# A change to a kernel

A Trainium2 kernel in Tile. Each change is traced through the code before it is run; then its result is given, and at the end why.

## The inputs

From the reference program:

~~~python
D_MODEL = 1024
BATCH = 1
SEQ = 512
DEPTH = 2
DEC_BATCH = 8
DEC_SEQ = 4
PAST_LEN = 4096
PAGE_SIZE = 128
N_META = 16
N_MIXERS = 2
N_GDN = (DEPTH + 1) // 2
N_RWKV = DEPTH // 2
GDN_HEADS = 8
GDN_DK = 128
GDN_DV = 128
GDN_QK = GDN_HEADS * GDN_DK
GDN_V = GDN_HEADS * GDN_DV
GDN_CONV = 4
GDN_CONV_DIM = 2 * GDN_QK + GDN_V
GDN_IN = GDN_CONV_DIM + GDN_V + 2 * GDN_HEADS
GDN_CHUNK = 64
RWKV_N = 64
RWKV_HEADS = D_MODEL // RWKV_N
DECAY_LORA = 64
AAA_LORA = 64
MV_LORA = 32
GATE_LORA = 160
D_FF = 2816
FFN_CONV = 3
RMS_EPS = 1e-6
L2_EPS = 1e-6
GN_EPS = 64e-5
kernel_name = 'hybrid_gdn_rwkv7_convffn_meta_step'
F32 = jnp.float32
_first_inputs = setup_inputs
_narrow_inputs = setup_inputs
~~~

The reference program's inputs, by name, type and shape:

~~~text
x_prompt: float32 [1, 512, 1024]
x_sample: float32 [8, 4, 1024]
state_gdn_S: float32 [1, 8, 8, 128, 128]
state_gdn_conv: float32 [1, 8, 3, 3072]
state_rwkv_S: float32 [1, 8, 16, 64, 64]
state_rwkv_shift: float32 [1, 8, 1024]
state_ffn_conv: float32 [2, 8, 2, 2816]
meta_tokens: float32 [16, 1024]
norm_mix: float32 [2, 1024]
norm_ffn: float32 [2, 1024]
norm_final: float32 [1024]
gdn_w_in: float32 [1, 1024, 4112]
gdn_conv_w: float32 [1, 4, 3072]
gdn_A_log: float32 [1, 8]
gdn_dt_bias: float32 [1, 8]
gdn_norm_w: float32 [1, 128]
gdn_w_out: float32 [1, 1024, 1024]
rwkv_mix: float32 [1, 6, 1024]
rwkv_wr: float32 [1, 1024, 1024]
rwkv_wk: float32 [1, 1024, 1024]
rwkv_wv: float32 [1, 1024, 1024]
rwkv_wo: float32 [1, 1024, 1024]
rwkv_w0: float32 [1, 1024]
rwkv_w1: float32 [1, 1024, 64]
rwkv_w2: float32 [1, 64, 1024]
rwkv_a0: float32 [1, 1024]
rwkv_a1: float32 [1, 1024, 64]
rwkv_a2: float32 [1, 64, 1024]
rwkv_g1: float32 [1, 1024, 160]
rwkv_g2: float32 [1, 160, 1024]
rwkv_k_k: float32 [1, 1024]
rwkv_k_a: float32 [1, 1024]
rwkv_r_k: float32 [1, 16, 64]
rwkv_ln_w: float32 [1, 1024]
rwkv_ln_b: float32 [1, 1024]
rwkv_v0: float32 [0, 1024]
rwkv_v1: float32 [0, 1024, 32]
rwkv_v2: float32 [0, 32, 1024]
ffn_w_up: float32 [2, 1024, 5632]
ffn_conv_w: float32 [2, 3, 2816]
ffn_w_down: float32 [2, 2816, 1024]
~~~

## The kernel

This version passes the check below. Parts that the changes do not touch are left out, as marked.

~~~python
import math
from contextlib import ExitStack
import numpy as np
import concourse.bass as bass
import concourse.tile as tile
from concourse import mybir
F32 = mybir.dt.float32
F32R = mybir.dt.float32r
I32 = mybir.dt.int32
AF = mybir.ActivationFunctionType
ALU = mybir.AluOpType
AX = mybir.AxisListType
PSUM = bass.MemoryType.PSUM
# ... lines 14 to 19 stand in the diff
KF = 22
NB = 8
class Env:
    invlag, invlag2, ls1, ls2 = 30.0, 40.0, 2.25, 2.0
    fair = 0
    d1, d2, d3, d4, a1 = 0.5, 0.5, 0.0, 0.0, 0
    def __init__(self, tc, stack, I, O):
        self.tc, self.nc, self.I, self.O = tc, tc.nc, I, O
        self.stack = stack
    def pool(self, name, bufs=1, space=None, stack=None):
        kw = {} if space is None else {"space": space}
        return (stack or self.stack).enter_context(self.tc.tile_pool(name=name, bufs=bufs, **kw))
def setup(E):
    nc = E.nc
    E.plan, E.ready = [], []
    E.const = E.pool("const")
    E.wp = E.pool("wp", WB)
    E.xp = E.pool("xp")
    E.pd = E.pool("pd", 2, PSUM)
    E.pv = E.const.tile([P, PV_N], F32, tag="pv", name="pv")
    nc.scalar.dma_start(out=E.pv, in_=E.I["pv"])
    E.cm = E.const.tile([P, CM_N], F32, tag="cm", name="cm")
    E.rest = E.const.tile([P, 48], F32, tag="rest", name="rest")
    nc.vector.tensor_scalar(E.rest, pvec(E, "mix", 0, 48), -1.0, 1.0, op0=ALU.mult, op1=ALU.add)
    E.ones = E.cm[:, CM["ones"]:CM["ones"] + P]
    E.ident = E.cm[:, CM["ident"]:CM["ident"] + P]
def pvec(E, name, j=0, n=1):
    return E.pv[:, PV[name] + j:PV[name] + j + n]
def load_piece(E, src, kt, M, lo_eng, R=P):
# ... lines 49 to 54 left out
    lo_eng.tensor_tensor(lo[:R, :kt, :M], raw[:R, :kt, :M], hi[:R, :kt, :M].bitcast(F32), op=ALU.subtract)
    return hi, lo
def load_stack(E, src, R, lo, tag):
# ... lines 58 to 62 left out
    nc.vector.tensor_tensor(hi[lo], raw[lo], hi[lo].bitcast(F32), op=ALU.subtract)
    return hi
def plan(E, src, kts, M=P, eng=None, R=P):
    k = 0
    for kt in kts:
        E.plan.append((src[:, k:k + kt, :], kt, M, eng or E.nc.vector, R))
        k += kt
def fetch(E):
    while len(E.ready) <= AHEAD and E.plan:
        a = E.plan.pop(0)
        E.ready.extend(a() if callable(a) else [load_piece(E, *a)])
def dense_g(E, kts, xs, split, M=P, hook=None, room=None):
    nc = E.nc
    ps = (room or E.pd).tile([P, 2, 512], F32, tag="pd", name="pd")
    halves = [(0, 0, split), (1, split, T)]
    K = sum(kts)
    k = 0
    for kt in kts:
        fetch(E)
        hi, lo = E.ready.pop(0)
        for kk in range(kt):
            xh, xl = xs[k]
            for w, x in ((hi, xh), (hi, xl), (lo, xh)):
                for b, c0, c1 in halves:
                    nc.tensor.matmul(ps[:M, b, :c1 - c0], lhsT=w[:, kk, :M], rhs=x[:, c0:c1],
                                     start=(k == 0 and w is hi and x is xh),
                                     stop=(k == K - 1 and w is lo))
            if hook is not None:
                hook(k)
            k += 1
            yield 0.715
    return ps
def dense_halves(E, kts, xs, split):
    nc = E.nc
    ps = E.pd.tile([P, 2, 512], F32, tag="pd", name="pd")
    w = []
    for kt in kts:
        fetch(E)
        hi, lo = E.ready.pop(0)
        w += [(hi[:, k, :], lo[:, k, :]) for k in range(kt)]
    for b, c0, c1 in ((0, 0, split), (1, split, T)):
        for k, ((hi, lo), (xh, xl)) in enumerate(zip(w, xs)):
            for i, (a, x) in enumerate(((hi, xh), (hi, xl), (lo, xh))):
                nc.tensor.matmul(ps[:, b, :c1 - c0], lhsT=a, rhs=x[:, c0:c1], start=(k == i == 0), stop=(k == len(xs) - 1 and i == 2))
    return ps
def dense(E, kts, xs, split, M=P, room=None):
    g = dense_g(E, kts, xs, split, M, None, room)
    while True:
        try:
            next(g)
        except StopIteration as e:
            return e.value
# ... lines 115 to 120 left out
    return E.xp.tile([P, KD, T], dtype, tag=f"big{ring}", name=name, bufs=2)
# ... lines 122 to 125 left out
def split_x(E, x, g, xh, xl):
    nc = E.nc
    if g is None:
        nc.scalar.activation(xh, x, AF.Copy)
        nc.vector.tensor_tensor(xl, x, xh.bitcast(F32), op=ALU.subtract)
    else:
        nc.scalar.activation(xh, x, AF.Copy, scale=g)
        nc.vector.scalar_tensor_tensor(xl, x, g, xh.bitcast(F32), op0=ALU.mult, op1=ALU.subtract)
class Norm:
    def __init__(self, E):
        self.E, self.n = E, 0
        self.acc = E.xp.tile([P, T], F32, tag="s", name="s", bufs=2)
    def add(self, x, tmp, spread=False):
        E, nc = self.E, self.E.nc
        if self.n == 0:
            sq = self.acc
        elif self.n < KD - 1:
            sq = tmp.tile([P, T], F32, tag="sq", name="sq")
        else:
            sq = self.last = E.xp.tile([P, T], F32, tag="s", name="sl", bufs=2)
        if spread and self.n % 2:
            nc.vector.tensor_tensor(sq, x, x, op=ALU.mult)
        else:
            nc.scalar.activation(sq, x, AF.Square)
        if 0 < self.n < KD - 1:
            nc.gpsimd.tensor_tensor(self.acc, self.acc, sq, op=ALU.add)
        self.n += 1
    def scale(self, bank):
        E, nc = self.E, self.E.nc
        ps = bank([8])
# ... lines 156 to 170 left out
def first_input(E):
    nc = E.nc
    with ExitStack() as st:
        tp = E.pool("x0", 2, stack=st)
        norm, pair = Norm(E), big_pair(E, "x", (0, 0))
        xs = [tp.tile([P, T], F32, tag="x", name="x", bufs=KD) for _ in range(KD)]
        for m in range(KD):
            nc.sync.dma_start(out=xs[m], in_=E.I["xT"][m])
            if m == 3:
                nc.sync.dma_start(out=E.cm, in_=E.I["cm"])
        for m in range(KD):
            split_x(E, xs[m], pvec(E, "norm_mix0", m), pair[0][:, m], pair[1][:, m])
            norm.add(xs[m], tp, True)
    return pair, norm
def plan_ffn(E, layer):
    for j in range(KF):
        plan(E, E.I["w_up"][layer, j], [KD])
        plan(E, E.I["w_up"][layer, KF + j], [KD])
    for m in range(KD):
        plan(E, E.I["w_down"][layer, m], [8, 8, 6])
def ffn(E, layer, xs, norm, ring, x_dram, sink):
    nc, I, O = E.nc, E.I, E.O
    with ExitStack() as st:
        ar = E.pool(f"ffn{layer}", 1, stack=st)
        tp = E.pool(f"ffnt{layer}", 2, stack=st)
        state = ar.tile([P, KF, 16], F32, tag="fst", name="fst")
        nc.sync.dma_start(out=state, in_=I["ffn_state"][layer])
# ... lines 198 to 201 left out
        for j in range(KF):
            ps = dense(E, [KD], xs, 296)
            if j == 0:
                s = norm.scale(bank)
# ... lines 206 to 216 left out
            wj = [pvec(E, f"ffn_conv{layer}", j * 3 + i) for i in range(3)]
# ... lines 218 to 225 left out
            ps = dense(E, [KD], xs, 280)
# ... lines 227 to 234 left out
            nc.vector.tensor_tensor(hl, h, hh.bitcast(F32), op=ALU.subtract)
            hs.append((hh, hl))
        nc.sync.dma_start(out=O["ffn_new"][layer], in_=news)
        for m in range(KD):
            xo = tp.tile([P, T], F32, tag="xo", name="xo")
            nc.sync.dma_start(out=xo, in_=x_dram[m])
            ps = dense(E, [8, 8, 6], hs, 280)
# ... lines 242 to 245 left out
def rsqrt(E, tp, out, x, shape, tag, rows=None):
# ... lines 247 to 249 left out
    if rows is not None:
# ... lines 251 to 258 left out
class Weave:
    def __init__(self, E, ls):
        self.tc, self.ls, self.fair = E.tc, ls, E.fair
        self.now, self.idle, self.slots, self.chains, self.banks = 0.0, 0.0, [], [], []
    def chain(self, g, delay=0.0, first=False, run=False, ahead=0):
        if run:
            delay += next(g)[1] * self.ls
        self.chains.insert(0 if first else len(self.chains), [g, self.now + delay, ahead])
    def step(self):
        self.banks = [t for t in self.banks if t > self.now]
        for c in sorted(self.chains, key=lambda c: c[1]) if self.fair else self.chains:
            if c[1] <= self.now and len(self.banks) <= 2:
# ... lines 271 to 280 left out
                if w is None:
# ... lines 282 to 287 left out
        while self.slots:
            gate, g = self.slots[0]
            if gate is not None:
                if not gate():
                    return False
                self.slots[0][0] = None
                if LOG:
                    print(f"{self.now:.0f} slot {g.__name__}")
# ... lines 296 to 298 left out
            except StopIteration:
                self.slots.pop(0)
        return False
    def run(self):
        while self.slots or self.chains:
# ... lines 304 to 308 left out
def tri_inverse(E, U, L, tmp, n, R, w=None):
    nc = E.nc
    nc.gpsimd.memset(L.rearrange("p a b -> p (a b)")[:n, 0:R * R:R + 1], -1.0)
    for i in range(R - 2, -1, -1):
        m = R - i
        c0 = i if w is None else 0
        k = m if w is None else w
        t = tmp[:n, :m * k].rearrange("p (a b) -> p a b", a=k)
# ... lines 317 to 319 left out
def plan_gdn(E):
    g = E.nc.gpsimd
    plan(E, E.I["w_ab"], [KD], 32)
    for m in (*range(8, 16), *range(8), *range(16, 32)):
        plan(E, E.I["w_in"][m], [KD], eng=None if m in (8, 9) else g)
    for m in range(KD):
        plan(E, E.I["gdn_out"][m], [KD])
def bank_of(pg):
    def bank(shape):
        t = pg.tile([P, 512], F32, tag="pg", name="pg")
# ... lines 330 to 337 left out
def gdn(E, xp, norm, x_dram, sink):
    nc, I, O = E.nc, E.I, E.O
    H = 8
    xs = tiles(xp)
    st = ExitStack()
    with st:
# ... lines 344 to 348 left out
        nc.sync.dma_start(out=gc, in_=I["gc"])
# ... lines 350 to 370 left out
        tp = E.pool("gdnt", 2, stack=stA)
        nc.gpsimd.memset(sq, 1.0)
        ps = dense(E, [KD], xs, 280, M=32)
        first = [dense(E, [KD], xs, 296)]
        s = norm.scale(bank_of(pq))
        first.append(dense(E, [KD], xs, 296, room=pe))
        ab = tp.tile([32, T], F32, tag="vT", name="ab")
        nc.vector.tensor_tensor(halves280(ab), ps[:32, :, :280], halves280(s[:32]), op=ALU.mult)
        W = Weave(E, E.ls1)
# ... lines 380 to 384 left out
        def gates():
# ... lines 386 to 393 left out
            nc.vector.tensor_tensor(g, abt[:, :, 0:8], pvec(E, "gdn_dt", 0, 8).unsqueeze(1).to_broadcast([P, 5, 8]), op=ALU.add)
            nc.scalar.activation(t1, g, AF.Abs)
            nc.scalar.activation(t1, t1, AF.Exp, scale=-1.0)
            nc.scalar.activation(beta, abt[:, :, 8:16], AF.Exp, scale=-1.0)
            ea = ar.tile([P, 8], F32, tag="ea", name="ea")
            nc.scalar.activation(ea, pvec(E, "gdn_A", 0, 8), AF.Exp)
            nc.vector.tensor_scalar(t2, t1, 1.0, None, op0=ALU.add)
            nc.scalar.activation(t3, t2, AF.Ln)
            nc.vector.scalar_tensor_tensor(t1, t2, -1.0, t1, op0=ALU.add, op1=ALU.subtract)
# ... lines 403 to 417 left out
            for i, e in ((0, eg), (1, esl)):
                nc.scalar.activation(e[:, 1:5, :], pq[:, i, 1:5, :], AF.Exp)
                nc.scalar.activation(e[:48, 0, :], pq[:48, i, 0, :], AF.Exp)
# ... lines 421 to 423 left out
            nc.scalar.activation(egl, pl, AF.Exp)
# ... lines 425 to 427 left out
            for h in range(H):
# ... lines 429 to 433 left out
                nc.scalar.activation(AQ[:, h, :, 1, :], pdm, AF.Exp)
# ... lines 435 to 443 left out
            nc.scalar.activation(AQ0[:, :, 1, :], pdm[:48], AF.Exp)
# ... lines 445 to 447 left out
        def conv_tile(m, out):
            conv_out(m, (yield from dense_g(E, [KD], xs, 296)), out)
        def conv_out(m, ps, out):
            stt = tp.tile([P, 8, 3], F32, tag="cst", name="cst")
            nc.sync.dma_start(out=stt, in_=I["gdn_state"][m])
# ... lines 453 to 465 left out
            cw = [pvec(E, "gdn_conv", m * 4 + i) for i in range(4)]
            ct = tp.tile([P, 584], F32, tag="ct", name="ct", bufs=1)
            nc.scalar.activation(cv, gp[:, 0:584], AF.Copy, scale=cw[0])
            nc.scalar.activation(ct, gp[:, 3:587], AF.Copy, scale=cw[3])
# ... lines 470 to 475 left out
        def slot_k(h):
            yield from conv_tile(8 + h, K[:, h, :])
            W.chain(ktokens(h), 5.0)
        def slot_q(h):
            yield from conv_tile(h, Q[:, h, :])
            W.chain(qtokens(h), 5.0)
# ... lines 482 to 492 left out
        def masked(X, h, i):
            while masks[0] <= h:
                yield None
            pa = bank([4, P])
            for c in range(4):
                o, n = col(1 + c)
                nc.tensor.matmul(pa[:, c, :], lhsT=K[:, h, o:o + n], rhs=X[:, h, o:o + n], start=True, stop=True)
            for c in range(4):
                a = AQ[:, h, c]
                nc.vector.scalar_tensor_tensor(a[:, i], pa[:, c], w[:, h, 1 + c:2 + c], a[:, 1], op0=ALU.mult, op1=ALU.mult)
            yield 0.9, 0.7, 1
            while masks[0] < 9:
                yield None
            pa = bank([48])
            nc.tensor.matmul(pa[:48], lhsT=K[:, h, 0:48], rhs=X[:, h, 0:48], start=True, stop=True)
            a = AQ0[:, h]
            nc.vector.scalar_tensor_tensor(a[:, i], pa[:48], w[:48, h, 0:1], a[:, 1], op0=ALU.mult, op1=ALU.mult)
            yield 0.1, 1.0, 1
        def ktokens(h):
            while not masks[0]:
# ... lines 513 to 539 left out
            if done[0] == 8:
# ... lines 541 to 543 left out
                W.chain(inverse(), 4.0)
        def qtokens(h):
            token_major(Q, h, 1)
            yield 0.5, 1.0, 2
            while done[0] <= h:
# ... lines 549 to 551 left out
        def inverse():
            Lt = ar.tile([P, 32, 32], F32, tag="zi", name="il", bufs=4)
            U = ar.tile([P, 32, 32], F32, tag="zi", name="iu", bufs=4)
            tmp = ar.tile([P, 1024], F32, tag="zi", name="it", bufs=4)
# ... lines 556 to 563 left out
            nc.sync.dma_start(out=U0, in_=I["ublk"])
            tri_inverse(E, U, Lt, tmp, P, 32)
            nc.sync.dma_start(out=UI.rearrange("j n i t -> (j n) i t"), in_=U)
            tri_inverse(E, U0, L0, tmp, 96, 16, 4)
# ... lines 568 to 577 left out
            for p in range(2):
                W.chain(merges(p))
        def merges(p):
# ... lines 581 to 595 left out
            for b0 in (0, 64):
# ... lines 597 to 600 left out
                nc.scalar.activation(Ap[r1, :, r2], pu[r1], AF.Copy, scale=-1.0)
                if b0 == 0:
# ... lines 603 to 605 left out
                    nc.scalar.activation(Tt[r2, :, 0:32], pt[r2], AF.Copy, scale=-1.0)
# ... lines 607 to 616 left out
            nc.scalar.activation(Ap[lo, :, up], pu[lo], AF.Copy, scale=-1.0)
            if p < 2:
                W.chain(merges(p + 2), 2.0)
            yield 0.95, 1.5, 1
        def slot_v(h):
            v = tp.tile([P, T], F32, tag="vT", name="vT")
            yield from conv_tile(16 + h, v)
            W.chain(vtokens(h, v), 5.0)
        def vtokens(h, v):
# ... lines 626 to 632 left out
            nc.scalar.activation(vtok0[:, h], p0[:48], AF.Copy, scale=nk[:48, h, 0:1])
            yield 0.5, 2.0, 2
        zs = []
        def slot_z(h):
            ps = yield from dense_g(E, [KD], xs, 280)
            if h % 2 == 0:
                zs.append(ar.tile([P, 2, T], F32, tag="zi", name="z", bufs=4))
# ... lines 640 to 642 left out
        for h in range(2):
            conv_out(8 + h, first[h], K[:, h, :])
        st0.close()
        bank = bank_of(E.pool("pg", 4, PSUM, stack=st))
        W.chain(gates(), 3.0)
        for h in range(2):
            W.chain(ktokens(h), 5.0)
        W.slots = [[None, f(h)] for f in (slot_k, slot_q, slot_v) for h in range(H)][2:]
        W.slots += [[None, slot_z(h)] for h in range(H)]
# ... lines 652 to 656 left out
        tp = E.pool("gdnr", 2, stack=stC)
# ... lines 658 to 669 left out
        nc.vector.tensor_tensor(ks0[r3], ktok0[r3], ks0[r3].bitcast(F32), op=ALU.subtract)
        ms = ar.tile([P, H, 5], F32, tag="ms", name="ms")
        nw = pvec(E, "gdn_norm", 0, 1)
# ... lines 673 to 677 left out
        def c0_load(h):
            S0s[h] = Xa[:, h % 4]
            nc.sync.dma_start(out=S0s[h], in_=I["gdn_S0"][h])
# ... lines 681 to 696 left out
        def c0_c(h):
# ... lines 698 to 704 left out
            nc.vector.tensor_tensor(ys[32:64], py[:32], ys[:32].bitcast(F32), op=ALU.subtract)
# ... lines 706 to 750 left out
        sg = samples()
        def finish(c, n, o, rows, tok):
# ... lines 753 to 756 left out
            eng = nc.vector if c == 4 else nc.gpsimd
            for hf in range(2):
                hs = slice(4 * hf, 4 * hf + 4)
                eng.tensor_tensor(tok[:, hs], tok[:, hs], rs[:rows, hs].unsqueeze(2).to_broadcast([rows, 4, P]), op=ALU.mult)
            for hf in range(2):
# ... lines 762 to 765 left out
                for p in range(2):
                    h = 4 * hf + 2 * p
                    nc.vector.scalar_tensor_tensor(K[:, h:h + 2, o:o + n], pt[:, 2 * p:2 * p + 2], nw,
# ... lines 769 to 774 left out
        for c in range(4):
# ... lines 776 to 780 left out
            for p in range(4):
# ... lines 782 to 791 left out
                next(sg, 0)
            for p in range(4):
# ... lines 794 to 798 left out
                next(sg, 0)
            for p in range(4):
# ... lines 801 to 812 left out
                next(sg, 0)
            if c:
                finish(c, P, col(c)[0], P, vtok[:, c - 1])
        for _ in sg:
# ... lines 817 to 826 left out
        tp = E.pool("gdno", 2, stack=st)
        ot = tiles(os_)
        for m in range(KD):
            xo = tp.tile([P, T], F32, tag="xo", name="xo")
            nc.sync.dma_start(out=xo, in_=x_dram[m])
            ps = dense_halves(E, [KD], ot, 280)
            nc.vector.tensor_tensor(halves280(xo), ps[:, :, :280], halves280(xo), op=ALU.add)
            sink(m, xo, tp)
KAP = math.exp(-0.5)
def plan_rwkv(E):
    g, I = E.nc.gpsimd, E.I
    for a in FIRST:
# ... lines 839 to 847 stand in the diff
    E.plan.append(lambda: [load_stack(E, I["w_g2b"], 96, slice(64, 96), "hi")])
    for i in range(2):
        for m in range(KD):
            plan(E, I["w_o"][m][:, 4 * i:4 * i + 4, :], [4])
def col64(c):
    return (0, 48) if c == 0 else (48 + 64 * (c - 1), 64)
def tri_inplace(E, X, tmp, n, R):
    nc = E.nc
    nc.gpsimd.memset(X.rearrange("p a b -> p (a b)")[:n, 0:R * R:R + 1], 1.0)
    N = tmp.shape[1]
    for i in range(R - 2, -1, -1):
        m = R - 1 - i
        step = min(m, N // m)
        for c1 in range(R, i + 1, -step):
            c0 = max(c1 - step, i + 1)
            m1, k = c1 - i - 1, c1 - c0
            t = tmp[:n, :m1 * k].rearrange("p (a b) -> p a b", a=k)
            nc.vector.tensor_tensor(t.rearrange("p n j -> p j n"), X[:n, i + 1:c1, c0:c1],
                                    X[:n, i, i + 1:c1].unsqueeze(2).to_broadcast([n, m1, k]), op=ALU.mult)
# ... lines 867 to 870 left out
def first_lora(E, name, parts):
    nc = E.nc
    M = parts[-1][1]
    raw, hi, lo = [E.wp.tile([P, KD, P], t, tag=g, name=g)[:, :, :M] for g, t in (("raw", F32), ("hi", F32R), ("lo", F32R))]
    nc.scalar.dma_start(out=raw, in_=E.I[name])
    for a, b, j, i in parts:
        mix = (E.rest if i == 0 else pvec(E, "mix", 0, 48))[:, 8 * j:8 * j + 8]
        nc.gpsimd.tensor_tensor(raw[:, :, a:b], raw[:, :, a:b], mix.unsqueeze(2).to_broadcast([P, KD, b - a]), op=ALU.mult)
    nc.scalar.activation(hi, raw, AF.Copy)
    nc.vector.tensor_tensor(lo, raw, hi.bitcast(F32), op=ALU.subtract)
    if name == "w_g1b":
        E.g1b = raw[:, :, 32:]
    return hi, lo
def rwkv(E, xp, norm, x_dram, sink):
    nc, I, O = E.nc, E.I, E.O
    st = ExitStack()
    with st:
        ar = E.pool("rw", 1, stack=st)
        dp = E.pool("rwd", 1, DRAM, stack=st)
        pg = E.pool("pr", 4, PSUM, stack=st)
        bank = bank_of(pg)
        KR = ar.tile([P, KD, 9, 2, 64], F32, tag="KR", name="KR")
        KB = ar.tile([P, KD, 9, 2, 64], F32, tag="KB", name="KB")
        for t in (KR, KB):
            for i in range(2):
                nc.gpsimd.memset(t[:, :, 0, i, 48:64], 0.0)
        el = ar.tile([P, KD, 17], F32, tag="el", name="el")
        ssq = ar.tile([P, 9, 16], F32, tag="ssq", name="ssq")
        nw = ar.tile([P, 9, 16], F32, tag="nw", name="nw")
        rc = ar.tile([P, RC_N], F32, tag="rc", name="rc")
        nc.sync.dma_start(out=rc, in_=I["rc"])
# ... lines 902 to 910 left out
        UI = dp.tile([2, 2, 8, 8, 32, 32], F32, tag="UI", name="UI")
        LI0 = dp.tile([2, 3, 8, 16, 16], F32, tag="LI0", name="LI0")
        UI0 = dp.tile([2, 3, 8, 16, 16], F32, tag="UI0", name="UI0")
        x2 = dp.tile([KD, P, T], F32, tag="x2", name="x2")
        W = Weave(E, E.ls2)
        B = {}
        up, dn = slice(64, 128), slice(0, 64)
        stT = ExitStack()
        tp = E.pool("rwt", 2, stack=stT)
        reset = tp.tile([P, 576], F32, tag="reset", name="reset", bufs=1)
        nc.sync.dma_start(out=reset, in_=I["reset"])
# ... lines 922 to 931 stand in the diff
        s = norm.scale(bank)
        def scaled(tag, ps, r=slice(0, P), bufs=2):
            n = r.stop - r.start
            t = tp.tile([P, 576], F32, tag=tag, name="lora", bufs=bufs)[:n, :T]
            nc.vector.tensor_tensor(halves280(t), ps[r, :, :280], halves280(s[:n]), op=ALU.mult)
            return t
        la, lg = scaled("sq", pa), scaled("th", pg, bufs=1)
        ps = dense(E, [KD], xs, 280, M=64)
        pz = bank([8])[:32]
        for k in range(KD):
            nc.tensor.matmul(pz, lhsT=E.g1b[:, k, :], rhs=shift[:, k, 0:8], start=(k == 0), stop=(k == KD - 1))
        lc, t = scaled("sg", ps, slice(0, 32), 1), scaled("sq", ps, slice(32, 64))
        nc.vector.tensor_copy(t[:, 3:28:4], pz[:, 1:8])
        nc.vector.tensor_tensor(lc[:, 0:1], lc[:, 0:1], pz[:, 0:1], op=ALU.add)
        nc.gpsimd.memset(t[:, 31:32], 0.0)
        nc.vector.tensor_tensor(lc[:, 1:], lc[:, 1:], t[:, :T - 1], op=ALU.add)
        def to_gate(t, i):
            n = t.shape[0]
            nc.scalar.activation(t, t, AF.Sigmoid)
            nc.sync.dma_start(out=gd[:n, i], in_=t)
        to_gate(lc, 1)
# ... lines 953 to 959 stand in the diff
            nc.vector.tensor_tensor(t[:, 0:1], t[:, 0:1], ps[:, 1, 279:280], op=ALU.add)
            nc.vector.tensor_tensor(t[:, 1:], t[:, 1:], l[:, :T - 1], op=ALU.add)
        before(la, pa, "sq", 2)
        th = [tp.tile([P, 576], F32R, tag=g, name=g, bufs=1)[:, :T] for g in ("tha", "dc")]
        tl = tp.tile([P, T], F32R, tag="thl", name="thl", bufs=1)
        for i, r in enumerate((dn, up)):
            nc.scalar.activation(th[i][r], la[r], AF.Copy if i == 0 else AF.Tanh)
            if i:
                nc.scalar.activation(la[r], la[r], AF.Tanh)
            nc.vector.tensor_tensor(tl[r], la[r], th[i][r].bitcast(F32), op=ALU.subtract)
            nc.scalar.activation(th[i][(up, dn)[i]], la[r], AF.Copy)
        XX, H = big(E, F32, "XX", 0), big(E, F32, "H", 1)
        for m in range(KD):
            nc.sync.dma_start(out=H[:, m], in_=x_dram[m])
            nc.vector.scalar_tensor_tensor(H[:, m], H[:, m], pvec(E, "norm_mix1", m), s, op0=ALU.mult, op1=ALU.mult)
            eng = nc.gpsimd if m % 2 else nc.vector
            eng.tensor_tensor(XX[:, m, 1:], H[:, m, :T - 1], H[:, m, 1:], op=ALU.subtract)
            nc.vector.tensor_tensor(XX[:, m, 0:33:4], shift[:, m], H[:, m, 0:33:4], op=ALU.subtract)
        nc.gpsimd.tensor_copy(shn[:, :, 0:8], H[:, :, 3:32:4])
        nc.gpsimd.tensor_copy(shn[:, :, 8], H[:, :, T - 1])
        nc.sync.dma_start(out=O["rwkv_sh"], in_=shn)
        def produce(j, k):
            t = tp.tile([P, T], F32, tag="mixed", name="mixed")
            nc.vector.scalar_tensor_tensor(t, XX[:, k], pvec(E, "mix", 8 * j + k), H[:, k], op0=ALU.mult, op1=ALU.add)
            nc.scalar.activation(xh[:, k], t, AF.Copy)
            eng = nc.gpsimd if k % 2 else nc.vector
            eng.tensor_tensor(xl[:, k], t, xh[:, k].bitcast(F32), op=ALU.subtract)
        while True:
            try:
                next(pg)
            except StopIteration as e:
                pg = e.value
                break
        before(lg, pg, "sq", 2)
        to_gate(lg, 0)
        def making(j):
            return lambda k: produce(j, k)
        def slot(evac, M=P, hook=None, split=280):
            ps = yield from dense_g(E, [KD], xs, split, M, hook)
            evac(ps[:, :, :280] if split == 280 else ps)
        def pieces(ps, t):
            f = ps.rearrange("p a b -> p (a b)")[:, 48:976].rearrange("p (a b) -> p a b", b=464)[:, :, :256]
            return ((ps[:, 0, :48], t[:, 0, :48]),
                    (f.rearrange("p a (b c) -> p a b c", c=64), t[:, 1:9].rearrange("p (a b) c -> p a b c", a=2)))
# ... lines 1004 to 1020 stand in the diff
                        nc.tensor.matmul(bs[b], lhsT=w[r, m, :], rhs=x[r, c0:c1], start=(x is not tl), stop=(x is tl))
                then(m, bs)
                yield 0.47, E.d4, 2
        def sigmoids(t, bs, bias):
            for a, b in ((bs[0][:, :48], t[:, 0, :48]), (bs[0][:, 48:], t[:, 1:5, :]), (bs[1], t[:, 5:9, :])):
# ... lines 1026 to 1071 stand in the diff
                        else:
                            nc.vector.scalar_tensor_tensor(b, a, sc, b, op0=ALU.mult, op1=ALU.mult)
                W.chain(sums(m, sq), 2.0)
            return f
        def sums(m, sq):
            pt = bank([9, 2])
            for c in range(9):
                o, n = col64(c)
                nc.tensor.matmul(pt[64:128, c, :], lhsT=sq[:, o:o + 64], rhs=blk2, start=True, stop=True)
            nc.vector.tensor_copy(ssq[64:128, :, 2 * m:2 * m + 2], pt[64:128])
            if m % 4 == 3:
                hs = slice(2 * m - 6, 2 * m + 2)
                q = ssq[64:128, :, hs]
                nc.vector.tensor_scalar(q, q, 1e-6, None, op0=ALU.add)
# ... lines 1086 to 1093 stand in the diff
        def chunks4(x):
            return x[:, :4096].rearrange("p (c h i t) -> p c h i t", c=4, h=8, i=2)
        def after_keys():
            stT.close()
            ap = E.pool("rwa", 1, stack=stA)
            xx = XX.rearrange("p k t -> p (k t)")
            B["lo"] = [chunks4(xx), None]
            A58 = ap.tile([P, 4096], F32, tag="A58", name="A")
            B["hi"] = [chunks4(A58), None]
            B["scr"] = [xx, A58]
            a0 = ap.tile([P, 2, 8, 48], F32, tag="A0", name="A0")
            A0[0] = (a0[:, 0], a0[:, 1])
            B["TY"] = ap.tile([P, 16, 32], F32, tag="TY", name="TY")
            B["prod"] = ap.tile([P, T], F32, tag="prod", name="prod")
            B["ks"] = ap.tile([P, 512], F32, tag="ks", name="ks")
            W.chain(rec(0), ahead=E.a1)
            W.chain(all_products(0))
            W.chain(ktokens(0))
            yield 0, 0, 0
# ... lines 1113 to 1122 left out
        def products(G, c):
            o, n = col64(c)
            pa = [bank([4, 2, 64]) for hh in range(2)]
            for u in range(4):
                for hh in range(2):
                    r = slice(64 * hh, 64 * hh + 64)
                    nc.tensor.matmul(pa[hh][:, u], lhsT=KB[r, 4 * G + u, c], rhs=KR[r, 4 * G + u, c], start=True, stop=True)
            for hh in range(2):
                if c == 0:
                    for i in range(2):
                        nc.vector.tensor_tensor(A0[G][i][:, hh::2], pa[hh][:, :, i, :n],
                                                mask0[:, i].unsqueeze(1).to_broadcast([P, 4, n]), op=ALU.mult)
                else:
                    nc.vector.tensor_tensor(A[G][c][:, hh::2], pa[hh],
                                            mask.rearrange("p (a b) -> p a b", a=2).unsqueeze(1).to_broadcast([P, 4, 2, n]), op=ALU.mult)
            L = A0[G][1][up] if c == 0 else A[G][c][up, :, 1, :]
            nc.gpsimd.tensor_tensor(L, L, ssq[up, c, 8 * G:8 * G + 8].unsqueeze(2).to_broadcast([64, 8, n]), op=ALU.mult)
            yield 1.72, E.d1, 2
        def to_inverse(G, c, L):
            if c == 0:
                for j in range(3):
                    r = slice(16 * j, 16 * j + 16)
                    nc.sync.dma_start(out=LI0[G, j].rearrange("h i t -> i h t"), in_=L[r, :, r])
                W.chain(inverse0(G), 3.0)
            else:
                for j in range(2):
                    r = slice(32 * j, 32 * j + 32)
                    nc.sync.dma_start(out=LI[G, j, c - 1].rearrange("h i t -> i h t"), in_=L[r, :, r])
# ... lines 1151 to 1156 stand in the diff
                for u in range(4):
                    for hh in range(2):
                        r = slice(64 * hh, 64 * hh + 64)
                        nc.tensor.matmul(pa[hh][up, u, :n], lhsT=KB[r, 4 * G + u, c, 1, :], rhs=KR[r, 4 * G + u, c, 1, :n], start=True, stop=True)
                L = E.xp.tile([P, T], F32, tag="s", name="L", bufs=2)[up, :512].rearrange("p (h t) -> p h t", h=8)[:, :, :n]
                mk = mask0[up, 1] if c == 0 else mask[up, 64:128]
                for hh in range(2):
                    nc.vector.tensor_tensor(L[:, hh::2], pa[hh][up, :, :n], mk.unsqueeze(1).to_broadcast([64, 4, n]), op=ALU.mult)
                nc.gpsimd.tensor_tensor(L, L, ssq[up, c, 8 * G:8 * G + 8].unsqueeze(2).to_broadcast([64, 8, n]), op=ALU.mult)
                to_inverse(G, c, L)
                yield 0.9, E.d2, 2
        prod_done, merged = [False, False], [set(), set()]
        def inverse(G):
            X, tmp = B["X"], B["tmp"]
            nc.sync.dma_start(out=X, in_=LI[G].rearrange("j c h i t -> (j c h) i t"))
            for _ in tri_inplace(E, X, tmp, P, 32):
# ... lines 1173 to 1175 left out
            while not prod_done[G]:
# ... lines 1177 to 1182 left out
            W.chain(merge(G, 0), first=True)
        def inverse0(G):
            X = B["X"].rearrange("p a b -> p (a b)")[:24, :256].rearrange("p (a b) -> p a b", a=16)
            nc.sync.dma_start(out=X, in_=LI0[G].rearrange("j h i t -> (j h) i t"))
            for _ in tri_inplace(E, X, B["tmp"], 24, 16):
# ... lines 1188 to 1190 left out
            while not prod_done[G]:
# ... lines 1192 to 1196 left out
        def merge(G, q):
# ... lines 1198 to 1210 left out
            nc.scalar.activation(Ac[r1, :, 1, 32:64], pu[r1], AF.Copy, scale=-1.0)
            yield 1.0, 0.5, 1
            merged[G].update((2 * q + 1, 2 * q + 2))
            if q < 3:
                W.chain(merge(G, q + 1), first=True)
        def ktokens(G):
            hp = slice(4 * G, 4 * G + 4)
            for c in range(9):
                pt = bank([4, P])
                kc = KB[:, hp, c].rearrange("p k i t -> p k (i t)")
                if c:
                    ks = B["ks"].rearrange("p (a b) -> p a b", a=4)
                    nc.gpsimd.tensor_tensor(ks, kc, el[:, hp, 8 + c:9 + c].to_broadcast([P, 4, P]), op=ALU.mult)
# ... lines 1224 to 1232 left out
            if G == 0:
                W.chain(ktokens(1))
        ktdone = [False, False]
        v = H
        def ev_v(m):
            def f(ps):
                nc.scalar.activation(halves280(v[:, m]), ps, AF.Copy)
                W.chain(vtokens(m), 2.0)
            return f
        def vtokens(m):
# ... lines 1243 to 1255 left out
            while plock:
                yield None
            plock.append(1)
            prod = B["prod"]
            nc.gpsimd.tensor_tensor(prod[:, :48], KR[:, m, 0, 0, :48], KB[:, m, 0, 0, :48], op=ALU.mult)
            nc.gpsimd.tensor_tensor(prod[:, 48:].rearrange("p (a b) -> p a b", b=64), KR[:, m, 1:9, 0, :], KB[:, m, 1:9, 0, :], op=ALU.mult)
            brk = ar.tile([P, P], F32, tag="brk", name="brk")
            nc.vector.tensor_scalar(brk, blk, pvec(E, "rw_rk", m), None, op0=ALU.mult)
# ... lines 1264 to 1272 left out
        zdone, plock = set(), []
        kbf = KB.rearrange("p k c i t -> p (k c i t)")
        G1 = kbf[:, 4608:4608 + KD * T].rearrange("p (k t) -> p k t", k=KD)
        gated, pending = [], []
        def gates():
            fetch(E)
            pieces = [E.ready.pop(0)]
            fetch(E)
            pieces.append(E.ready.pop(0))
            for b in range(2):
# ... lines 1283 to 1292 left out
                nc.vector.tensor_tensor(gl[:, 0], g0[:, 0], gh[:, 0].bitcast(F32), op=ALU.subtract)
                nc.vector.tensor_tensor(gh[r, 1], g0[r, 1], gh[r, 1].bitcast(F32), op=ALU.subtract)
                (hi, lo), w1 = pieces
                for m in range(KD):
                    ps = bank([280])
                    for w, x in ((hi, gh), (hi, gl), (lo, gh)):
                        nc.tensor.matmul(ps, lhsT=w[:, m, :], rhs=x[:, 0], start=(w is hi and x is gh), stop=False)
                    nc.tensor.matmul(ps, lhsT=w1[:96, m, :], rhs=gh[:96, 1], start=False, stop=True)
                    nc.scalar.activation(G1[:, m, hc], ps, AF.Copy, scale=pvec(E, "rw_lnw", m))
                    nc.vector.scalar_tensor_tensor(v[:, m, hc], v[:, m, hc], pvec(E, "rw_lnb", m), ps, op0=ALU.add, op1=ALU.mult)
                    yield 0.47
            gated.append(1)
# ... lines 1305 to 1311 left out
        def evac_SA(dst, ps, r, c, h0, n):
            nc.vector.tensor_tensor(dst.rearrange("p a (u d) -> p (a u) d", u=2), ps.rearrange("p a (u d) -> p (a u) d", u=2),
                                    nw[r, c, h0:h0 + n].unsqueeze(2).to_broadcast([r.stop - r.start, n, 64]), op=ALU.mult)
        def rec(G):
# ... lines 1316 to 1319 left out
            def scaled_S(e):
                nc.gpsimd.tensor_tensor(Se, S, el[:, hp, e:e + 1].to_broadcast([P, 4, P]), op=ALU.mult)
            while not (0 in merged[G] and ktdone[G] and zdone >= set(range(4 * G, 4 * G + 4))):
# ... lines 1323 to 1328 left out
            if G == 1:
                W.chain(samples(1))
# ... lines 1331 to 1344 left out
            while ylock[0]:
# ... lines 1346 to 1352 left out
            for r in (dn, up):
                nc.vector.tensor_tensor(S[r, :, r], ps[r, :, r], el[r, hp, 8:9].to_broadcast([64, 4, 64]), op=ALU.mult)
# ... lines 1355 to 1357 left out
            W.chain(outnorm(G, Y[0], a, 32, 16, KR[:, hp, 0, 0, 32:48], Y[1].rearrange("p a (u d) -> p a u d", u=2), 0), run=True)
            yield 1.3, 0.8, 2
            for c in range(1, 9):
                while c not in merged[G]:
# ... lines 1362 to 1364 left out
                for p in range(4):
                    nc.tensor.matmul(ps1[:, p, :], lhsT=KR[:, 4 * G + p, c].rearrange("p a b -> p (a b)"), rhs=S[:, p, :], start=(p == 0), stop=False)
# ... lines 1367 to 1377 left out
                while c % 2 and ylock[i]:
# ... lines 1379 to 1396 left out
                if c % 2 == 0:
                    o = col64(c - 1)[0]
                    W.chain(outnorm(G, Y[i], slice(0, P), o, P, KR[:, hp, c - 1:c + 1, 0, :], KR[:, hp, c - 1:c + 1, 0, :], i), run=True)
                if c == 4 and G == 0:
                    W.chain(samples(0))
            for hh, r in enumerate((dn, up)):
                nc.sync.dma_start(out=O["rwkv_Sp"][hp, hh].rearrange("p k d -> k p d"), in_=S[r, :, r])
            if G == 0:
                W.chain(rec(1), first=True, ahead=E.a1)
        def outnorm(G, Yt, r, o, n, t, room, lock):
# ... lines 1407 to 1411 left out
            nc.gpsimd.tensor_tensor(y, y, mu[r].unsqueeze(2).to_broadcast([n, 8, 64]), op=ALU.subtract)
# ... lines 1413 to 1430 left out
            else:
                nc.scalar.activation(t, py, AF.Copy)
                pending.append(lambda: finish(t))
            if lock is not None:
# ... lines 1435 to 1437 left out
        def samples(G):
# ... lines 1439 to 1449 left out
            def load(p):
                for r in (dn, up):
                    nc.sync.dma_start(out=S0b[r, :, r], in_=I["rwkv_S0"][p, r])
                nc.sync.dma_start(out=S0, in_=I["rwkv_S0"][p])
# ... lines 1454 to 1459 left out
            for q in range(4):
                p = 4 * G + q
                load(p)
                for i in range(2):
                    x = KR[:, p, 0, i, 0:32].rearrange("p (b t) -> p b t", t=4)
# ... lines 1465 to 1493 left out
                nc.gpsimd.tensor_tensor(S0, S0, el[:, p, 0:8].unsqueeze(2).to_broadcast([P, 8, 64]), op=ALU.mult)
                nc.sync.dma_start(out=O["rwkv_Ss"][p], in_=S0)
                yield 0.86, 0.5, 1
            W.chain(outnorm(G, ys, a, 0, 32, KR[:, 4 * G:4 * G + 4, 0, 0, 0:32],
# ... lines 1498 to 1502 left out
        def out_half():
            ot = split_half(0, big(E, F32R, "osA", 0))
            for m in range(KD):
                ps = yield from dense_g(E, [4], ot, 280)
                t = E.xp.tile([P, T], F32, tag="s", name="xs", bufs=2)
                nc.scalar.activation(halves280(t), ps[:, :, :280], AF.Copy)
                nc.sync.dma_start(out=x2[m], in_=t)
        def products2():
            second_room()
            for w in all_products(1):
                yield w[0]
        def seconds():
            for i, (r, f) in enumerate(((dn, ev_a), (up, ev_w))):
# ... lines 1516 to 1523 stand in the diff
        W.run()
        assert normed == [6, 6]
        stA.close()
        tp = E.pool("rwo", 2, stack=st)
        ot = split_half(1, big(E, F32R, "osB", 1))
        for m in range(KD):
            xo = tp.tile([P, T], F32, tag="xo", name="xo")
            xa = tp.tile([P, T], F32, tag="xa", name="xa")
            nc.sync.dma_start(out=xo, in_=x_dram[m])
            nc.sync.dma_start(out=xa, in_=x2[m])
            nc.gpsimd.tensor_tensor(xo, xo, xa, op=ALU.add)
            ps = dense(E, [4], ot, 280)
# ... lines 1536 to 1539 left out
def layout():
    global PV_N, CM_N, RC_N, GC_N
    n = 0
    for name, w in (("eps", 1), ("norm_mix0", 8), ("norm_mix1", 8), ("norm_ffn0", 8), ("norm_ffn1", 8), ("norm_final", 8),
                    ("ffn_conv0", 66), ("ffn_conv1", 66), ("gdn_conv", 96), ("gdn_dt", 8), ("gdn_A", 8), ("gdn_norm", 1),
                    ("mix", 48), ("rw_w0", 8), ("rw_a0", 8), ("rw_kk", 8), ("rw_ka", 8), ("rw_rk", 8),
# ... lines 1546 to 1569 left out
def tile_w(W):
    K, M = W.shape
    return np.ascontiguousarray(W.reshape(K // P, P, M // P, P).transpose(2, 1, 0, 3))
def prep(a):
# ... lines 1574 to 1592 left out
    for n, k in (("rw_w0", "rwkv_w0"), ("rw_a0", "rwkv_a0"), ("rw_kk", "rwkv_k_k"), ("rw_ka", "rwkv_k_a"),
# ... lines 1594 to 1656 left out
def body(nc, tc, I, O):
    with ExitStack() as st:
        E = Env(tc, st, I, O)
# ... lines 1660 to 1666 left out
        def to_pair(pair, norm, gain, dram):
            def sink(m, x, tp):
                nc.sync.dma_start(out=dram[m], in_=x)
                norm.add(x, tp)
                split_x(E, x, pvec(E, gain, m), pair[0][:, m], pair[1][:, m])
            return sink
        def to_tile(t, norm, gain, dram):
            def sink(m, x, tp):
                if dram is not None:
                    nc.sync.dma_start(out=dram[m], in_=x)
                norm.add(x, tp)
                nc.scalar.activation(t[:, m], x, AF.Copy, scale=pvec(E, gain, m))
# ... lines 1679 to 1681 left out
        def then(make, ring, gain, dram):
            def sink(m, x, tp):
                if m == 0:
                    n = Norm(E)
                    if make is big_pair:
# ... lines 1687 to 1694 left out
        gdn(E, p0, n0, I["xT"], then(big_pair, (0, 1), "norm_ffn0", res[0]))
# ... lines 1696 to 1699 left out
        s = later["n"].scale(bank_of(E.pool("pf", 3, PSUM)))
        tp = E.pool("fin", 3)
        for m in range(KD):
            y = tp.tile([P, T], F32, tag="y", name="y")
            eng = nc.gpsimd if m % 3 == 2 else nc.vector
            eng.tensor_tensor(y, x[:, m], s, op=ALU.mult)
            nc.sync.dma_start(out=O["y"][m], in_=y)
def kernel(**inputs):
# ... lines 1708 to 1711 left out
    I = {k: nc.dram_tensor(k, v.shape, F32, kind="ExternalInput").ap() for k, v in arrays.items()}
    O = {k: nc.dram_tensor("out_" + k, v, F32, kind="ExternalOutput").ap() for k, v in OUTS.items()}
    with tile.TileContext(nc, schedule_with_timeline_sim=True) as tc:
        body(nc, tc, I, O)
# ... lines 1716 to 1720 left out
    sh = r["rwkv_sh"].transpose(1, 0, 2).reshape(1024, 9)
    fn = r["ffn_new"].transpose(0, 2, 1, 3).reshape(2, KF * P, 18)
    return (c(y[48:])[None], c(y[:32]).reshape(8, 4, 1024),
            c(r["gdn_Sp"])[None, None], c(cv[:, 24:].T)[None, None],
            c(r["rwkv_Sp"].reshape(16, 64, 64).transpose(0, 2, 1))[None, None], c(sh[:, 8])[None, None],
# ... lines 1726 to 1728 left out
            c(sh[:, :8].T)[None], c(fn[:, :, :16].reshape(2, KF * P, 8, 2).transpose(0, 2, 3, 1)))
~~~

## The check

Each version is built for the chip and then run in the instruction-level simulator with its race detector on. The run must end, and the outputs must be finite and agree with the reference within bounds. A version can fail by a data race, a semaphore race, a deadlock, NaN or inf, wrong values, a read of memory that it has not written, or a refusal by the build. The simulator fills memory that was never written with NaN and refuses most reads of bytes that still belong to an earlier tile. Tile gives a tile its slot at its first write; tiles of one tag take their slots in the order in which the code first writes them, while other ready work may be reordered; a deadlock over slots is found when the kernel is built.

## Change 1, to the kernel above

~~~diff
--- before.py
+++ after.py
@@ -14,6 +14,7 @@
 DRAM = bass.MemoryType.DRAM
 P = 128
 AHEAD, WB = 1, 2
+NRAW = 4
 T = 560
 NS = 32
 KD = 8
@@ -839,9 +840,7 @@
         E.plan.append(lambda a=a: [first_lora(E, *a)])
     E.plan.append(lambda: [load_stack(E, I["w_a2"], P, slice(64, 128), "hi")])
     E.plan.append(lambda: [load_stack(E, I["w_w2"], P, slice(0, 64), "lo")])
-    for m in range(KD):
-        plan(E, I["w_r"][m], [KD], eng=g)
-    for n in ("w_k", "w_v"):
+    for n in ("w_k", "w_r", "w_v"):
         for m in range(KD):
             plan(E, I[n][m], [KD], eng=g)
     plan(E, I["w_g2a"], [KD], eng=g)
@@ -922,10 +921,10 @@
         shift = tp.tile([P, KD, 9], F32, tag="shift", name="shift", bufs=1)
         nc.gpsimd.memset(shift[:, :, 8:9], 0.0)
         nc.sync.dma_start(out=shift[:, :, 0:8], in_=I["rwkv_shift"])
-        sh = [tp.tile([P, KD, 9], F32R, tag=f"sh{i}", name="sh", bufs=1) for i in range(2)]
+        sh = [x.rearrange("p a b -> p (a b)")[:, :72].rearrange("p (a b) -> p a b", b=9).bitcast(F32R) for x in (ssq, nw)]
         nc.scalar.activation(sh[0], shift, AF.Copy)
         nc.vector.tensor_tensor(sh[1], shift, sh[0].bitcast(F32), op=ALU.subtract)
-        shn = tp.tile([P, KD, 9], F32, tag="shn", name="shn", bufs=1)
+        shn = el[:, :, 0:9]
         xs = tiles(xp)
         xh, xl = xp
         pa, pg = [dense(E, [KD], xs, 280) for _ in range(2)]
@@ -953,7 +952,7 @@
         for x, y in zip(xp, sh):
             nc.gpsimd.tensor_copy(x[:, :, 3:32:4], y[:, :, 1:9])
             nc.gpsimd.tensor_copy(x[:, :, T - 1:T], y[:, :, 0:1])
-        pa, pg = dense(E, [KD], xs, 280), dense_g(E, [KD], xs, 280, hook=lambda k: produce(0, k))
+        pa, pg = dense(E, [KD], xs, 280), dense_g(E, [KD], xs, 280, hook=lambda k: produce(2, k))
         def before(t, ps, tag, n):
             l = scaled(tag, ps, bufs=n)
             nc.scalar.activation(l[:, 3:32:4], ps[:, 0, 3:32:4], AF.Copy)
@@ -1004,17 +1003,14 @@
         def ev_r(m):
             def f(ps):
                 for a, b in pieces(ps, KR[:, m, :, 0, :]):
-                    if m < 4:
-                        nc.vector.tensor_copy(b, a)
-                    else:
-                        nc.vector.tensor_tensor(b, a, b, op=ALU.mult)
-                if m == 3:
-                    assert decayed
-                    for k in range(4):
-                        decays(k)
+                    nc.vector.tensor_tensor(b, a, b, op=ALU.mult)
+                if m == KD - 1:
+                    W.chain(after_keys(), first=True)
             return f
         def second(i, rows, w, then):
-            for m in range(KD):
+            for m in (range(KD) if i == 0 else (*range(NRAW, KD), *range(NRAW))):
+                while i and m < NRAW and m not in raws:
+                    yield None
                 bs = [bank([304]), bank([256])]
                 for x, r in ((th[i], slice(0, P)), (tl, rows)):
                     for b, c0, c1 in ((0, 0, 304), (1, 304, T)):
@@ -1026,46 +1022,58 @@
                 nc.scalar.activation(b, a if len(b.shape) == 2 else a.rearrange("p (a b) -> p a b", b=64), AF.Sigmoid, bias=bias)
         def ev_a(m, bs):
             sigmoids(KB[:, m, :, 1, :], bs, pvec(E, "rw_a0", m))
-        decayed = []
+        decayed, raws, sgs = set(), set(), {}
+        def tmp(tag):
+            return tp.tile([P, 9, 64], F32, tag=tag, name=tag, bufs=1)
         def ev_w(m, bs):
-            sigmoids(KB[:, m, :, 0, :], bs, pvec(E, "rw_w0", m))
-            if m == KD - 1:
-                for k in range(4, KD):
-                    decays(k)
-                decayed.append(1)
+            sgs[m] = tmp(("sg", "th")[m % 2])
+            if m < 2:
+                nc.gpsimd.memset(sgs[m][:, 0, 48:64], 0.0)
+            sigmoids(sgs[m], bs, pvec(E, "rw_w0", m))
+            decays(m)
         B["X"] = ar.tile([P, 32, 32], F32, tag="X", name="X")
         B["tmp"] = ar.tile([P, 384], F32, tag="tri", name="tri")
         ka1 = ar.tile([P, KD], F32, tag="ka1", name="ka1")
         nc.vector.tensor_scalar(ka1, pvec(E, "rw_ka", 0, KD), -1.0, 1.0, op0=ALU.mult, op1=ALU.add)
         def decays(m):
-            def tmp(tag, bufs):
-                return tp.tile([P, 9, 64], F32, tag=tag, name=tag, bufs=bufs)
-            sg, c = tmp("sg", 1), tmp("dc", 1)
             r, kx, e2, a = KR[:, m, :, 0, :], KR[:, m, :, 1, :], KB[:, m, :, 0, :], KB[:, m, :, 1, :]
-            e1 = c if m < 4 else r
-            nc.scalar.activation(sg, e2, AF.Copy)
+            sg, c = sgs.pop(m), tmp(("tha", "cs")[m % 2])
             nc.vector.tensor_tensor_scan(c.rearrange("p a b -> p (a b)"), reset, sg.rearrange("p a b -> p (a b)"), 0.0,
                                          op0=ALU.mult, op1=ALU.add)
-            nc.gpsimd.tensor_tensor(sg, c, sg, op=ALU.subtract)
-            nc.scalar.activation(kx, sg, AF.Exp, scale=-KAP)
+            nc.gpsimd.tensor_tensor(kx, c, sg, op=ALU.subtract)
+            nc.scalar.activation(kx, kx, AF.Exp, scale=-KAP)
             nc.scalar.activation(e2, c, AF.Exp, scale=KAP)
-            nc.scalar.activation(e1, c, AF.Exp, scale=-KAP)
-            nc.gpsimd.tensor_copy(el[:, m, 0:8], e1[:, 0, 3:32:4])
-            nc.gpsimd.tensor_copy(el[:, m, 8:9], e1[:, 0, 47:48])
-            nc.gpsimd.tensor_copy(el[:, m, 9:17], e1[:, 1:9, 63])
-            if m < 4:
-                nc.vector.tensor_tensor(r, r, e1, op=ALU.mult)
-            m1 = tmp("sg", 1)
-            nc.vector.tensor_scalar(m1, a, pvec(E, "rw_ka", m), ka1[:, m:m + 1], op0=ALU.mult, op1=ALU.add)
+            if m >= NRAW:
+                nc.scalar.activation(r, c, AF.Exp, scale=-KAP)
             nc.gpsimd.tensor_tensor(a, a, e2, op=ALU.mult)
-            nc.vector.tensor_tensor(e2, e2, m1, op=ALU.mult)
+            nc.scalar.activation(e2, e2, AF.Copy, scale=ka1[:, m:m + 1])
+            nc.vector.scalar_tensor_tensor(e2, a, pvec(E, "rw_ka", m), e2, op0=ALU.mult, op1=ALU.add)
+            if m < NRAW:
+                for t, sc in scales(m):
+                    if sc is None:
+                        nc.gpsimd.tensor_tensor(t, t, r, op=ALU.mult)
+                    else:
+                        nc.vector.scalar_tensor_tensor(t, r, sc, t, op0=ALU.mult, op1=ALU.mult)
+                nc.scalar.activation(r, c, AF.Exp, scale=-KAP)
+            nc.gpsimd.tensor_copy(el[:, m, 0:8], r[:, 0, 3:32:4])
+            nc.gpsimd.tensor_copy(el[:, m, 8:9], r[:, 0, 47:48])
+            nc.gpsimd.tensor_copy(el[:, m, 9:17], r[:, 1:9, 63])
+            decayed.add(m)
+        def scales(m):
+            kk = pvec(E, "rw_kk", m)
+            return (KR[:, m, :, 1, :], kk), (KB[:, m, :, 0, :], None), (KB[:, m, :, 1, :], kk)
         def ev_k(m):
             def f(ps):
                 kk = pvec(E, "rw_kk", m)
                 sq = tp.tile([P, 576], F32, tag="sq", name="sq")[:, :T]
                 nc.scalar.activation(sq[:, :304], ps[:, 0, :304], AF.Square, scale=kk)
                 nc.scalar.activation(sq[:, 304:], ps[:, 1, :256], AF.Square, scale=kk)
-                for t, sc in ((KR[:, m, :, 1, :], kk), (KB[:, m, :, 0, :], None), (KB[:, m, :, 1, :], kk)):
+                if m < NRAW:
+                    for a, b in pieces(ps, KR[:, m, :, 0, :]):
+                        nc.vector.tensor_copy(b, a)
+                    raws.add(m)
+                for t, sc in scales(m) if m >= NRAW else ():
+                    assert m in decayed
                     for a, b in pieces(ps, t):
                         if sc is None:
                             nc.vector.tensor_tensor(b, a, b, op=ALU.mult)
@@ -1086,8 +1094,6 @@
                 nc.vector.reciprocal(q, q)
                 nc.vector.tensor_scalar(nw[64:128, :, hs], q, -1.0, None, op0=ALU.mult)
                 W.chain(early(m // 4))
-                if m == KD - 1:
-                    W.chain(after_keys(), first=True)
             yield 0.6, 0.5, 1
         stA = ExitStack()
         A, A0 = [{}, {}], [None, None]
@@ -1151,6 +1157,8 @@
                 if c == 8:
                     W.chain(inverse(G), 3.0)
         def early(G):
+            while not decayed >= set(range(4 * G, 4 * G + 4)):
+                yield None
             for c in range(9):
                 n = col64(c)[1]
                 pa = [bank([4, 64]) for hh in range(2)]
@@ -1516,8 +1524,8 @@
                 fetch(E)
                 yield from second(i, r, E.ready.pop(0), f)
         W.chain(seconds())
-        W.slots = [[None, slot(ev_r(m), hook=making(2) if m == 7 else None, split=304)] for m in range(KD)]
-        W.slots += [[None, slot(ev_k(m), hook=making(3) if m == 7 else None, split=304)] for m in range(KD)]
+        W.slots = [[None, slot(ev_k(m), hook=making(0) if m == 7 else None, split=304)] for m in range(KD)]
+        W.slots += [[None, slot(ev_r(m), hook=making(3) if m == 7 else None, split=304)] for m in range(KD)]
         W.slots += [[None, slot(ev_v(m))] for m in range(KD)]
         W.slots += [[None, products2()], [lambda: all(ktdone) and len(zdone) == KD and prod_done[1], gates()],
                     [lambda: normed[0] == 6 and bool(gated) and bool(merged[1]), out_half()]]
~~~

### Trace

1. Hunks in order.
- `NRAW = 4`, a new constant.
- `plan_rwkv`: weight order becomes w_k, w_r, w_v.
- `sh[0]`, `sh[1]` become F32R views of the first 72 columns of `ssq`, `nw`; tags sh0, sh1 go.
- `shn` becomes `el[:, :, 0:9]`; tag shn goes.
- The first hook produces mix 2 instead of 0.
- `ev_r` always multiplies into `KR[..0..]` and chains `after_keys` at m = 7.
- `second` for i = 1 runs m = 4..7, 0..3, the latter gated on `raws`.
- `ev_w` writes sigmoids into `rwt` tiles of tags sg and th, then calls `decays(m)`.
- `decays` uses tags tha and new cs, and is re-ordered.
- `ev_k` stores raw k in `KR[..0..]` for m < 4.
- `sums` no longer chains `after_keys`.
- `early` waits on `decayed`.
- Slots: k, r, v, with hooks `making(0)`, `making(3)`.

2. Weights and mixes. `pg` produces mix 2, k slots use w_k, the hook at k slot 7 produces mix 0, r slots use w_r, the hook at r slot 7 produces mix 3 for v. Plan and slots agree in order.

3. `sh` views. `ssq` is [P, 9, 16] = 144 columns; 72 reshape to [P, 8, 9]. Both views are written whole by the `activation` and the `tensor_tensor`, then read by the two `tensor_copy` lines into `xp`. Later `sums` overwrites `ssq[64:128]` in the same tile, a write-after-read that Tile tracks. Printed reads of `ssq` are on `up` and follow `sums`. The printed reads of `sh` are a VectorE subtraction and GpSimd copies, none a matmul operand, and F32R tiles already have F32 views through `bitcast`. Whether the builder checks a tile of dtype F32 written as F32R is not shown; the Trainium skill does not say. Offsets are 0, so alignment holds.

4. `shn`. Columns 0:8 and 8 of `el` are written by two copies and read by the `rwkv_sh` DMA, a [128, 8, 9] pattern with step 17 inside the tile. `decays` later writes `el[:, m, 0:9]`, traced after the DMA, so Tile orders it behind.

5. Tag th. Is the slot free when `ev_w` with odd m writes it? Its earlier tile is `lg = scaled("th", pg, bufs=1)`, last read by the DMA in `to_gate(lg, 0)`, traced before the weave. It is released. Tag sg held `lc`, finished in `to_gate(lc, 1)`. The size [P, 9, 64] = 576 matches.

6. Tag tha. `th = [... for g in ("tha", "dc")]`, so `th[0]` holds tha and `th[1]` holds dc, each with one slot. `seconds` runs i = 0 (`ev_a`, reads `th[0]`) to its end before i = 1 (`ev_w`, reads `th[1]`). `decays` runs only in i = 1 and asks for tha or cs, never dc. `th[0]` has no reader left by then, so no slot cycle forms. The first trip m = 4 takes sg, tha; m = 5 takes th, cs; m = 6 takes sg, tha again; the last, m = 3, takes th, cs. Each pair is consumed within its own `decays`.

7. The padding of `sgs[m]`. `sigmoids` writes `t[:, 0, :48]`, `t[:, 1:5, :]` and `t[:, 5:9, :]`: 48 + 256 + 256 = 560 of 576 columns. Columns `[:, 0, 48:64]` are left out. In the passing code the sigmoids went into `KB[:, m, :, 0, :]`, whose padding `nc.gpsimd.memset(t[:, :, 0, i, 48:64], 0.0)` had filled, and `activation(sg, e2, AF.Copy)` wrote all 576 columns of the new tile. That copy is removed.

8. Who writes the padding now? Only `if m < 2: nc.gpsimd.memset(sgs[m][:, 0, 48:64], 0.0)`. `tmp` makes a fresh tile on every call. The loop order for i = 1 is 4, 5, 6, 7, 0, 1, 2, 3, so the first trip is m = 4 and skips the memset. The scan then reads `sg.rearrange("p a b -> p (a b)")`, all 576 columns on 128 partitions, flat columns 48:64 among them (bytes 192 to 255 of each partition).

9. What lies in those bytes? The slot of tag sg last held `lc`, the tile `[P, 576]` sliced `[:32, :T]`. On partitions 0 to 31, columns 48:64 hold `lc` data, which belong to an earlier tile. On partitions 32 to 127 this tag's tile never wrote them. For m = 5 the slot of th holds `lg` over columns 0:560, again an earlier tile. The tile `sgs[4]` itself never wrote these 16 columns. Even with the order 0..7, m = 2 would be a new tile reading the zeros of `sgs[0]`. The simulator refuses most reads of bytes that still belong to an earlier tile, a scan's input among them, so the scan of m = 4 meets that refusal on every schedule, and m = 5, 6, 7, 2, 3 repeat it.

10. Does the build get that far? `assert m in decayed` at k slot 4: the chain must have done eight `ev_a` steps and `ev_w(4)` by the end of five slots of 8 × 0.715 = 5.72, about 28.6 units. Each `second` step yields 0.47 with delay `d4` = 0, so nine steps are short against that, unless the bank limit in `Weave.step` holds them back. Slots 5 to 7 give 5.72 more each. The deciding lines of `step` are left out. `raws` holds 0..3 after k slot 3, so the gate opens.

11. `after_keys` closes `stT`, which holds `tp`. It is now chained after r slot 7, eight slots after the last `tp` use in `ev_k` and after the last `produce`, which runs inside r slot 7 before its evacuation. `decays(0..3)` has all the r slots' lead: `ev_r(0)` needs `decays(0)` traced first, with no assert, and four k slots lie between `raws` filling and that point. The margin is large.

12. Arithmetic. Old: e2·(a·ka + ka1), a·e2. New: a ← a·e2, e2 ← e2·ka1, e2 ← a·ka + e2, which is the same. For m < 4 the raw k in `r` scales kx, e2 and a, then `r` is overwritten by exp(−KAP·c), which `ev_r` multiplies. The padding of `r` is 0 from the memset at that time. `ka1[:, m:m+1]` as an SBUF pointer scale is legal on ScalarE; GpSimd operands are all in SBUF. The `el` copies read `r` after the exp in both branches.

13. `early(0)` waits for `decayed` 0..3, so `products`-like reads of KB and KR follow their scaling. `early(1)` may be traced close to it; both share `B["X"]` through `inverse`, some of whose lines are left out.

14. Space. Tag cs adds 576 × 4 = 2304 bytes a partition; sh0, sh1 and shn give back 3 × 288 = 864, a net growth near 1440 bytes. Tags dc, tha, th and sg remain. The total cannot be formed from the printed lines, so a refusal for space stays possible only.

15. Weighing. Build refusals (space, the assert, the F32R views) are possible but not shown. The read in steps 8 and 9 is certain from the printed lines and falls at the first `decays`, m = 4, before any later ordering matter. A NaN from partitions 32 to 127 would follow only if the read were let through. The forecast is a refused read of memory that the tile has not written.

Verdict before the run: it reads memory that it has not written, or goes out of bounds (chance of passing: 12 in 100).

### Result

The version read memory that it had not written, or went out of bounds.

~~~text
RuntimeError: Attempt to read data for sbuf tensor sg_10038 (id: 882) accessed memory that's potentially conflicting with
  - oS_4545 (line 791, 
~~~

## Trying a fix

Steps 7 to 9 found it: sg_10038 fits a `sgs[m]` tile whose columns 48:64 nothing wrote. The message names oS_4545 as conflicting; 791 belongs to that entry, is left out in `gdn`, and the text is cut there. Every new tile needs its own zeros.

~~~diff
--- before.py
+++ after.py
@@ -1028,6 +1028,5 @@
         def ev_w(m, bs):
             sgs[m] = tmp(("sg", "th")[m % 2])
-            if m < 2:
-                nc.gpsimd.memset(sgs[m][:, 0, 48:64], 0.0)
+            nc.gpsimd.memset(sgs[m][:, 0, 48:64], 0.0)
             sigmoids(sgs[m], bs, pvec(E, "rw_w0", m))
             decays(m)
~~~

Each of the eight tiles now gets 16 zero columns beside the 560 that `sigmoids` writes, so the scan's 576 columns are all its own, under both tags sg and th. No space is added. The run reached the simulator, so the build's limits held before. What remains is a hidden second fault, chiefly the sharing of `B["X"]` between the inverses after the new wait in `early`. Chance of passing: 70 in 100.

The patched version passed the check.

The pass confirms that the unfilled padding was the fault: the only edit drops the `m < 2` guard. It does not show which m the simulator refused, and the patched version was not run on a chip. It cures the fault, as eight tiles are zeroed instead of two, under both tags. The cost is six more GpSimd memsets; nothing of the change is given up.

## Why change 1 failed

The check states the rule that decides the case: most reads of bytes that still belong to an earlier tile are refused, and the scan's read is one of them. A new tile from `tmp` owns only what its own writes cover, whatever an earlier tile of its tag had in the slot.

In the passing kernel the memset of `KB`'s padding and the full copy `activation(sg, e2, AF.Copy)` protected the scan.

On a chip (not run), stale values would enter the scan and the `Exp` calls. Whether they reach an output depends on `reset` and the masks, whose contents are not printed.

The trace in hindsight. Steps 7 to 9 decided it.

Step 15 is likely false in "A NaN from partitions 32 to 127 would follow": the message reports bytes in conflict with another tensor, so they likely held an earlier tile's data, not NaN fill. For the `sg` slot, step 9 named only `lc` as an earlier owner; the message names a tensor that is not `lc`.

Steps 10, 13 and 14 rested on left-out lines, step 3 on unknown builder behaviour, and step 11 on a timing estimate. The build succeeded, which settles space, `assert m in decayed` and the F32R views. The patched version's pass clears steps 11 and 13 for the simulator only.

To carry over. When a full-tile copy is replaced by partial writes into a fresh pool tile, list the columns that the next whole-tile read covers and check that each new tile writes them itself. An `if m < n` guard on that fill leaves the skipped tiles open in any loop order, because zeros from an earlier tile of the tag do not count.
